# A change to a kernel

A Trainium2 kernel in Tile. Each change is traced through the code before it is run; then its result is given, and at the end why.

## The inputs

From the reference program:

~~~python
D_MODEL = 1024
BATCH = 1
SEQ = 1024
DEPTH = 2
HEAD_DIM = 64
NSA_HEADS = 8
NSA_GROUPS = 2
NSA_HPG = NSA_HEADS // NSA_GROUPS
CMP_BLOCK = 32
CMP_STRIDE = 16
CMP_HIDDEN = 256
SEL_BLOCK = 64
N_SEL = 8
WINDOW = 512
FORCE_BONUS = 1e4
DSA_HEADS = 8
IDX_HEADS = 4
IDX_DIM = 64
DSA_TOPK_MAX = 256
Q_BLOCK = 128
N_BUCKETS = 32
T5_MAX_DIST = 128
N_ATTN_HEADS = NSA_HEADS + DSA_HEADS
LRU_WIDTH = 512
LRU_BLOCKS = 8
LRU_BLOCK_DIM = LRU_WIDTH // LRU_BLOCKS
CONV_WIDTH = 4
LRU_C = 8.0
MLSTM_HEADS = 4
MLSTM_DIM = 128
MLSTM_WIDTH = MLSTM_HEADS * MLSTM_DIM
MLSTM_CHUNK = 64
PLE_DIM = 256
RMS_EPS = 1e-6
NEG = -1e30
N_EVEN = (DEPTH + 1) // 2
N_ODD = DEPTH // 2
NSA_WIDTH = NSA_HEADS * HEAD_DIM
DSA_WIDTH = DSA_HEADS * HEAD_DIM
NSA_KV = NSA_GROUPS * HEAD_DIM
ATTN_SPLITS = (NSA_WIDTH, 6 * NSA_KV, 3 * NSA_HEADS, NSA_WIDTH,
               DSA_WIDTH, HEAD_DIM, HEAD_DIM, IDX_HEADS * IDX_DIM, IDX_DIM, IDX_HEADS, DSA_WIDTH)
ATTN_IN = sum(ATTN_SPLITS)
~~~

The reference program's inputs, by name, type and shape:

~~~text
x: float32 [1, 1024, 1024]
p: float32 [2, 1, 1024, 256]
norm_g: float32 [2, 1024]
final_g: float32 [1024]
ple_w: float32 [2, 256, 1024]
ple_gate_w: float32 [2, 1024, 1024]
t5_table: float32 [32, 16]
attn_w_in: float32 [1, 1024, 3292]
attn_w_out: float32 [1, 1024, 1024]
cmp_pos_k: float32 [1, 32, 64]
cmp_w1_k: float32 [1, 2048, 256]
cmp_w2_k: float32 [1, 256, 64]
cmp_pos_v: float32 [1, 32, 64]
cmp_w1_v: float32 [1, 2048, 256]
cmp_w2_v: float32 [1, 256, 64]
rec_w_in: float32 [1, 1024, 3592]
rec_w_out: float32 [1, 1024, 1024]
lru_conv_w: float32 [1, 4, 512]
lru_conv_b: float32 [1, 512]
lru_wa: float32 [1, 8, 64, 64]
lru_ba: float32 [1, 512]
lru_wx: float32 [1, 8, 64, 64]
lru_bx: float32 [1, 512]
lru_lambda: float32 [1, 512]
mlstm_conv_w: float32 [1, 4, 1024]
mlstm_conv_b: float32 [1, 1024]
mlstm_b_i: float32 [1, 4]
mlstm_b_f: float32 [1, 4]
~~~

## The kernel

This version passes the check below. Parts that the changes do not touch are left out, as marked.

~~~python
import math
from contextlib import ExitStack
import numpy as np
import concourse.bass as bass
import concourse.tile as tile
from concourse import mybir
from concourse._compat import with_exitstack
F32 = mybir.dt.float32
F32R = mybir.dt.float32r
BF = mybir.dt.bfloat16
I32 = mybir.dt.int32
AF = mybir.ActivationFunctionType
OP = mybir.AluOpType
AX = mybir.AxisListType
S = 1024
D = 1024
KT = 8
NT = 8
BIG = 1e30
INF = 3e38
AHEAD, MID = 6, 2
STEPS = (2, 3)
BURST = 2000
WARM = 14
LOAD, PREP, POST = 1, 5, 10
LB = 5
GAP = 6
FIRST = 5
FILL = (0,) * 8 + (2, 2, 2, 2, 1)
LATE = ()
PT = 6
LATER = ((0, 30), (80, 30))
DELAY = (7, 4)
HOLD = {1: 4, 2: 5}
PRI = 0
TINY = 1.1754943508222875e-38
EPS = 1e-6
C_ID, C_W, C_CM, C_FORCE, C_ANY, C_TRI, C_LAST, C_MLC, C_END = 0, 128, 512, 640, 768, 769, 897, 1025, 1153
def rd(ap):
    return ap.bitcast(F32)
class Pinned:
    def __init__(self, tc, eng):
        self.tc, self.eng = tc, eng
    def __getattr__(self, name):
        def call(*args, **kw):
            return self.tc.keep_in_program_order(getattr(self.eng, name)(*args, **kw))
        return call
@with_exitstack
def trunk_kernel(ctx: ExitStack, tc: tile.TileContext, a, out):
    nc = tc.nc
    T, V, A, G = nc.tensor, nc.vector, nc.scalar, nc.gpsimd
    const = ctx.enter_context(tc.tile_pool(name="const", bufs=1))
    wq = nc.gpsimd
    h1 = ctx.enter_context(tc.tile_pool(name="h1", bufs=8))
    dram = ctx.enter_context(tc.tile_pool(name="dram", bufs=1, space=bass.MemoryType.DRAM))
    def wide(pool, shape, dt=F32, name="wide"):
        return pool.tile(list(shape), dt, name=name, tag="wide")
    def tmp(dt=F32, name="tmp", shape=(128, 512)):
        return tmpp.tile(list(shape), dt, name=name, tag="tmp")
    def mm2(name="mm2"):
        return psum.tile([128, 1024], F32, name=name, tag="mm", bufs=2)
    def mm1(name="mm1"):
        return psum.tile([128, 512], F32, name=name, tag="m1", bufs=3)
    def mmn(name):
        return psum.tile([128, 512], F32, name=name, tag="n1", bufs=1)
    scopes = {}
    def enter(name, **kw):
        scopes[name] = ExitStack()
        return scopes[name].enter_context(tc.tile_pool(name=name, reuse_waits="tile", **kw))
    def leave(*names):
        for n in names:
            scopes.pop(n).close()
    l0 = enter("l0", bufs=1)
    psum = enter("ps0", bufs=1, space=bass.MemoryType.PSUM)
    xp = enter("xp", bufs=1)
    rel = enter("rel", bufs=4)
    bigp = enter("big", bufs=7)
    wts, stage = enter("wts", bufs=3), 3
    small = enter("small", bufs=1)
    tmpp = enter("tmp0", bufs=5)
    def big(dt=F32, name="big", shape=(128, 1024)):
        return bigp.tile(list(shape), dt, name=name, tag="big")
    def key(dt=F32R, name="key"):
        return l0.tile([128, 1024], dt, name=name, tag="key", bufs=5)
    cst = const.tile([128, 128], F32, name="cst")
    cst0 = l0.tile([128, C_TRI - C_W], F32, name="cst0")
    ident = cst[:, C_ID:C_ID + 128]
    gn = const.tile([128, 3, KT], F32, name="gn")
    ones = const.tile([128, 1], F32, name="ones")
    V.memset(ones, 1.0)
    zero = const.tile([128, 1], F32, name="zero")
    V.memset(zero, 0.0)
    junkc = const.tile([128, 1], F32, name="junkc")
    lo, hi = slice(0, 64), slice(64, 128)
    def split(h, l, src, eng=V):
        A.activation(h, src, AF.Copy)
        eng.tensor_tensor(l, src, rd(h), op=OP.subtract)
    HALF = (slice(0, 512), slice(512, 1024))
    def square_sum(x, acc):
        sq = tmp(name="sq")[:, :x.shape[1]]
        A.activation(sq, x, AF.Square)
        if acc is None:
            return sq
        V.tensor_tensor(sq, acc, sq, OP.add)
        return sq
    def rstd(parts, table):
        ps = mmn("ps_ss")
        T = Pinned(tc, nc.tensor)
        n = parts[0].shape[1] // 128
        for t in range(n):
            for j, acc in enumerate(parts):
                T.matmul(ps[:, t:t + 1], acc[:, t * 128:(t + 1) * 128], ones, start=j == 0, stop=j == len(parts) - 1)
        v = small.tile([128, 3, n], F32, name="rs", bufs=2)
        V.tensor_scalar(v[:, 0], ps[:, :n], 1.0 / D, EPS, op0=OP.mult, op1=OP.add)
        if table:
# ... lines 116 to 121 left out
        for _ in range(1 if table else 3):
# ... lines 123 to 126 left out
    def along(v):
        r = mmn("ps_rs")
        for t in range(v.shape[1]):
            T.matmul(r[:, t * 128:(t + 1) * 128], v[:, t:t + 1].to_broadcast([128, 128]), ident, start=True, stop=True)
        return r
    def halves(pool, name):
        w = [wide(pool, (128, 2, 2, 512), F32R, name) for _ in range(KT // 2)]
        return [(w[k // 2][:, k % 2, 0], w[k // 2][:, k % 2, 1]) for k in range(KT)]
    def scaled(x, g, k, h, l):
        A.activation(h, x, AF.Copy, scale=gn[:, g, k:k + 1])
        V.scalar_tensor_tensor(l, x, gn[:, g, k:k + 1], rd(h), op0=OP.mult, op1=OP.subtract)
    def norms(acc, cols, rows, i, table=False, later=0):
        c = rstd(acc, table)
        V.tensor_copy(cols[:, i * 4:i * 4 + 4], c)
        with tc.high_priority(offset=-later):
            A.activation(rows[:, HALF[i]], along(c), AF.Copy)
    def weights(src, shape, dst=None, space=None):
        a, b = shape
        wh, wl = dst or (wts.tile([128, 1024], F32R, name="wh", tag="wh"),
                         wts.tile([128, 1024], F32R, name="wl", tag="wl"))
        step = max(1, 512 // b)
        for i in range(0, a, step):
            m = min(step, a - i) * b
            w = space or wts.tile([128, 512], F32, name="w", tag="w", bufs=stage)
            wq.dma_start(w[:, :m].rearrange("p (a b) -> p a b", b=b), src[:, i:min(a, i + step)])
            split(wh[:, i * b:i * b + m], wl[:, i * b:i * b + m], w[:, :m], G)
        return [(wh[:, i * b:i * b + b], wl[:, i * b:i * b + b]) for i in range(a)]
    def mm3(ps, wh, wl, xh, xl, first, last):
        T.matmul(ps, wh, xh, start=first, stop=False)
        T.matmul(ps, wh, xl, start=False, stop=False)
        T.matmul(ps, wl, xh, start=False, stop=last)
    def proj(src, X, nk=KT, w=None):
        w = w or weights(src, (nk, 128))
        ps = mm2("ps_proj")
        for c, sl in enumerate(HALF):
            for k in range(nk):
                mm3(ps[:, sl], *w[k], *X[c][k], k == 0, k == nk - 1)
        return ps
    def tokens(X, t, k):
        sl = slice(t % 4 * 128, t % 4 * 128 + 128)
        h, l = X[t // 4][k]
        return h[:, sl], l[:, sl]
    def pair(dt=F32R, n=("kh", "kl")):
        return big(dt, n[0]), big(dt, n[1])
    def times_norm(ps, scale=1.0):
        for sl in HALF:
            t = tmp(name="pn")
            V.scalar_tensor_tensor(t, ps[:, sl], scale, nrow[:, sl], op0=OP.mult, op1=OP.mult)
            yield sl, t
    def stack_q(ps, dst):
        for sl, t in times_norm(ps):
            for e in range(2):
                own, oth = slice(e * 64, e * 64 + 64), slice(64 - e * 64, 128 - e * 64)
                A.activation(dst[e][own, sl], t[own], AF.Copy)
                V.tensor_tensor(dst[e][oth, sl], t[own], rd(dst[e][own, sl]), OP.subtract)
    def stack_k(t, own, kh, kl):
        oth = slice(64 - own.start, 128 - own.start)
        A.activation(kh[own], t[own], AF.Copy)
        A.activation(kh[oth], t[own], AF.Copy)
        V.tensor_tensor(kl[own], t[own], rd(kh[own]), OP.subtract)
        V.tensor_tensor(kl[oth], t[own], rd(kh[own]), OP.subtract)
    def stack_hl(t, own, k, A=A, V=V):
        oth = slice(64 - own.start, 128 - own.start)
        A.activation(k[own], t[own], AF.Copy)
        V.tensor_tensor(k[oth], t[own], rd(k[own]), OP.subtract)
    nc.sync.dma_start(gn, a["gn"])
    nc.gpsimd.dma_start(cst, a["cst"][:, :C_W])
    wbx = xp.tile([128, 4224], F32R, name="wbx", tag="x")
    wb = []
    ncol = const.tile([128, NT], F32, name="ncol")
    nrow = const.tile([128, S], F32, name="nrow")
    A.activation(ncol[:, :1], zero, AF.Sqrt)
    X = [halves(h1, "x0") for _ in range(2)]
    xin, win = [], []
    def load_x(i, k):
        x = key(F32, "x") if len(xin) < 5 else big(name="x")
        xin.append(x.rearrange("p (a b) -> p a b", a=2))
        for j in range(0, 2, 1 if len(xin) == 1 else 2):
            m = 1 if len(xin) == 1 else 2
            nc.sync.dma_start(xin[-1][:, j:j + m], a["x"][k + j:k + j + m, :, HALF[i]].rearrange("k p s -> p k s"))
    def load_wb(w, n):
        w = w[:, :n * 348].rearrange("p (a b) -> p a b", a=n)
        nc.scalar.dma_start(w, a["wb"][:, len(win):len(win) + n, :])
        win.extend(w[:, j] for j in range(n))
    load_x(0, 0)
    for j in range(2):
        load_wb(wts.tile([128, 512], F32, name="w", tag="w", bufs=stage), 1)
    load_x(0, 2)
    load_wb(small.tile([128, 1024], F32, name="wb", tag="bt"), 2)
    load_x(0, 4)
    load_wb(big(name="wb"), 2)
    load_x(0, 6)
    load_wb(big(name="wb"), 2)
    for k in range(0, KT, 2):
        load_x(1, k)
    idle = rel.tile([128, 512], BF, name="idle", tag="relu")
    V.memset(idle, 0.0)
    ps = mmn("ps_idle")
    for _ in range(WARM):
        T.matmul(ps, idle[:, :128], idle, start=True, stop=True)
    PV, PA, PG = Pinned(tc, V), Pinned(tc, A), Pinned(tc, G)
    part = lambda i, k: xin[4 * i + k // 2][:, k % 2]
    def scale_tile(i, k):
        h, l = X[i][k]
        PA.activation(h, part(i, k), AF.Copy, scale=gn[:, 0, k:k + 1])
        PV.scalar_tensor_tensor(l, part(i, k), gn[:, 0, k:k + 1], rd(h), op0=OP.mult, op1=OP.subtract)
    def square(i, k, acc):
        sq = tmp(name="sq")
        PA.activation(sq, part(i, k), AF.Square)
        if acc is not None:
            PV.tensor_tensor(sq, acc, sq, OP.add)
        return sq
    for k in range(KT):
        b = wbx[:, k * 696:k * 696 + 696] if k < 6 else big(F32R, "wb")
        wb.append((b[:, :348], b[:, 348:696]))
        PA.activation(wb[k][0], win[k], AF.Copy)
        PG.tensor_tensor(wb[k][1], win[k], rd(wb[k][0]), op=OP.subtract)
        scale_tile(0, k)
    acc = None
    for k in range(KT):
        acc = square(0, k, acc)
        scale_tile(1, k)
    norms([acc], ncol, nrow, 0, True)
    acc = None
    for k in range(KT):
        acc = square(1, k, acc)
    norms([acc], ncol, nrow, 1, True)
    def fetched(c):
        wh, wl = (wts.tile([128, 1024], F32R, name=n, tag=n) for n in ("wh", "wl"))
        parts = []
        for i in range(2):
            sl = slice(i * 512, i * 512 + 512)
            w = wts.tile([128, 512], F32, name="w", tag="w", bufs=stage)
            PG.dma_start(w.rearrange("p (a b) -> p a b", b=128), a["wa"][c][:, i * 4:i * 4 + 4])
            def part(w=w, sl=sl):
                PA.activation(wh[:, sl], w, AF.Copy)
                PG.tensor_tensor(wl[:, sl], w, rd(wh[:, sl]), op=OP.subtract)
            parts.append(part)
        return [(wh[:, k * 128:k * 128 + 128], wl[:, k * 128:k * 128 + 128]) for k in range(KT)], parts
    def prefetch(c):
        w, parts = fetched(c)
        for f in parts:
            f()
        return w
    PG.dma_start(cst0, a["cst"][:, C_W:C_TRI])
    wi3 = [prefetch(c) for c in range(3)]
    tok = l0.tile([128, NT, 348], F32, name="tok")
    gate, wi = tok[:, :, 320:344], tok[:, :, 344:]
    banks = [m[:, sl] for m in (mm2("ps_tok"), mm2("ps_tok")) for sl in HALF] + [mm1("ps_tok") for _ in range(3)]
    for t in range(NT):
        ps = banks[t] if t < 7 else mm2("ps_tok")
        for k in range(KT):
            mm3(ps[:, :348], *tokens(X, t, k), *wb[k], k == 0, k == KT - 1)
        A.activation(tok[:, t], ps[:, :348], AF.Copy, scale=ncol[:, t:t + 1])
    A.activation(gate, gate, AF.Sigmoid)
    A.activation(junkc, gate[:, NT - 1, :1], AF.Exp)
    V.tensor_scalar(wi, wi, 0.0625, None, op0=OP.mult)
    sm = small.tile([128, 288], F32, name="sm")
    nc.sync.dma_start(sm, a["sm"])
    pos, w2 = sm[:, :32].rearrange("p (a b) -> p a b", a=2), sm[:, 32:288].rearrange("p (a b c) -> p a b c", a=2, b=2)
    t5 = tmp(name="t5", shape=(96, 32))
    nc.sync.dma_start(t5, a["t5"])
    tb = small.tile([96, 16], F32, name="tb")
    tbb = small.tile([97, 16], BF, name="tbb")
    tbp = small.tile([96, 16], BF, name="tbp")
    ohb = small.tile([97, 2, 383], BF, name="ohb", tag="bt")
    nc.gpsimd.dma_start(ohb, a["oh"])
    V.memset(tbb[96:97], BIG)
    V.tensor_tensor(tb, t5[:, 16:], t5[:, :16], OP.subtract)
    for c in range(3):
        V.tensor_copy(tbp, tb)
        V.tensor_copy(tbb[c * 32:c * 32 + 32], tbp[c * 32:c * 32 + 32])
        V.tensor_tensor(tb, tb, tbp, OP.subtract)
    bd = dram.tile([16, 128, 385], F32, name="bd")
    bd1 = dram.tile([16, 384], F32, name="bd1")
    ps = mm1("ps_b")
    T.matmul(ps[:16, :383], tbb, ohb[:, 1], start=True, stop=True)
    brow = tmp(name="brow", shape=(16, 384))
    A.activation(brow[:, :383], ps[:16, :383], AF.Copy)
    nc.sync.dma_start(bd1[:, :383], brow[:, :383])
    for g in range(0, 16, 4):
        nc.scalar.dma_start(bd[g:g + 4, :, :383].rearrange("h p c -> p h c"),
                          bd1[g:g + 4, :383].unsqueeze(0).to_broadcast([128, 4, 383]))
    biasc = l0.tile([128, 8, 120], F32, name="biasc")
    G.memset(biasc[:, :, :48], 0.0)
    G.memset(biasc[:, :, 63:], BIG)
    ps = mm1("ps_bc")
    for i in range(15):
        c = i - 8
        T.matmul(ps[:, i * 16:(i + 1) * 16], ohb[:, 0, 96 - 16 * c:224 - 16 * c], tbb, start=True, stop=True)
    for j, h in enumerate((0, 2, 1, 3)):
        A.activation(biasc[:, j:8:4, 48:63], ps[:, :240].rearrange("p (j h) -> p h j", h=16)[:, h:8:4], AF.Copy)
    chunks = list(range(7, 23)) + [3, 4, 6, 5]
    got = []
    qi = []
    for c in range(2):
        q2 = pair(n=("qi", "qi"))
        stack_q(proj(None, X, w=wi3[c]), q2)
        qi += q2
        got.append(fetched(chunks[c]))
        for f in got[c][1]:
            f()
    ps = proj(None, X, w=wi3[2])
    ki, kb = pair(), key()
    for sl, t in times_norm(ps):
        stack_k(t, lo, ki[0][:, sl], ki[1][:, sl])
        stack_hl(t, hi, kb[:, sl])
    ps_first = mm2("ps_proj")
    def first_projection():
        for c, sl in enumerate(HALF):
            for k in range(KT):
                mm3(ps_first[:, sl], *got[0][0][k], *X[c][k], k == 0, k == KT - 1)
                yield
    T = Pinned(tc, nc.tensor)
    between = first_projection()
    for _ in range(3):
        next(between)
    xall = xp.tile([128, 4224], F32, name="xall", tag="x")
    mall = l0.tile([128, 4224], BF, name="mall")
    xs, ms = {}, {}
    POOL = ()
    for t in range(2, NT):
        n = 128 * (t + 1)
        xs[t] = xall[:, 64 * t * (t + 1) - 384:64 * t * (t + 1) - 384 + n]
        ms[t] = mall[:, 64 * t * (t + 1) - 384:64 * t * (t + 1) - 384 + n]
        for h in range(4):
            for c in range(0, n, 512):
                m = min(512, n - c)
                ps = mm1("ps_idx")
                for i in range(2):
                    T.matmul(ps[:, :m], qi[h][:, t * 128:(t + 1) * 128], ki[i][:, c:c + m], start=i == 0, stop=i == 1)
                x = xs[t][:, c:c + m]
                e = V
                r = rel.tile([128, 512], F32, name="relu", tag="relu")
                PA.activation(r[:, :m], ps[:, :m], AF.Relu)
                if h == 0:
                    e.tensor_scalar(x, r[:, :m], wi[:, t, 0:1], None, op0=OP.mult)
                else:
                    e.scalar_tensor_tensor(x, r[:, :m], wi[:, t, h:h + 1], x, op0=OP.mult, op1=OP.add)
            next(between, None)
        if t == 3:
            got.append(fetched(chunks[2]))
# ... lines 369 to 371 left out
    T = nc.tensor
    qd = dram.tile([4, NT, 64, 2, 4, 128], F32, name="qd")
    zd = dram.tile([8, 128, S], F32, name="zd")
    ks, kw = [key(), key()], [key(), key()]
    def keys_of_groups(t, dst, sl):
        stack_hl(t, lo, dst[0][:, sl])
        stack_hl(t, hi, dst[1][:, sl])
    w1 = [[], []]
    def load_w1(w, tiles):
        for v in tiles:
            m = v.shape[1] // 256
            v = v.rearrange("p (a b) -> p a b", b=256)
            nc.sync.dma_start(v, a["w1"][w][:, len(w1[w]):len(w1[w]) + m, :])
            w1[w] += [v[:, i] for i in range(m)]
    def small_tiles():
        return [rel.tile([128, 512], F32, name="w1", tag="relu") for _ in range(4)]
    def weight_tiles():
        return [rd(wts.tile([128, 1024], F32R, name="w1", tag=n)[:]) for n in ("wh", "wl")]
    load_w1(0, small_tiles())
    ACT_T = (2, 5, 7)
    thr = const.tile([128, 6], F32, name="thr")
    for t in range(2, NT):
        V.memset(thr[:, t - 2:t - 1], 128 * (t + 1) - (511.5 if t in ACT_T else 255.5))
    cnt = const.tile([128, 6], F32, name="cnt")
    pre = const.tile([128, 6], I32, name="pre")
    cand = const.tile([128, 6], I32, name="cand")
    ncand = const.tile([128, 6], F32, name="ncand")
    keep = const.tile([128, 6], I32, name="keep")
    kth = const.tile([128, 6], F32, name="kth")
    junk = xp.tile([128, 1024], BF, name="junk")
    junka = xp.tile([128, 1024], mybir.dt.int8, name="junka")
    equal = const.tile([128, 1], F32, name="equal")
    PA.activation(equal, zero, AF.Sign)
    V.tensor_scalar(equal, equal, -1.0, 1.0, op0=OP.mult, op1=OP.add)
    bigc = const.tile([128, 1], F32, name="bigc")
    V.memset(bigc, BIG)
    def count(x, thresh, op, dst):
        PV.tensor_scalar(junk[:, :x.shape[1]], x, thresh, None, op0=op, op1=OP.add, accum_out=dst)
    def search_step(bit, fill):
        PV.tensor_scalar(cand, pre, 1 << bit, None, op0=OP.bitwise_xor)
        for t in range(2, NT):
            j = slice(t - 2, t - 1)
# ... lines 414 to 418 left out
        for f in fill:
            f()
        PV.tensor_tensor(keep, cnt, thr, OP.is_le)
        PV.copy_predicated(pre, keep, cand)
    def search_end():
        PV.tensor_scalar(ncand, pre.bitcast(F32), -1.0, None, op0=OP.mult)
        PV.tensor_tensor(kth, pre.bitcast(F32), ncand, OP.max)
        PV.tensor_scalar(kth, kth, TINY, None, op0=OP.is_ge)
        PV.tensor_tensor(kth, kth, pre.bitcast(F32), OP.mult)
    def choose(t):
        j = slice(t - 2, t - 1)
        n = 128 * (t + 1)
        w = big(name="tk")
        if t in ACT_T:
            k = kth[:, j]
            PV.tensor_scalar(w[:, :n], xs[t], k, INF, op0=OP.is_lt, op1=OP.mult)
            PV.tensor_tensor_reduce(w[:, :n], w[:, :n], xs[t], 1.0, INF, OP.add, OP.min, k)
        else:
            k = pre[:, j].bitcast(F32)
        PA.activation(junka[:, :n], xs[t], AF.Sign, bias=k, scale=-1.0, accum_out=cnt[:, j])
        PV.tensor_scalar(junk[:, :n], xs[t], k, None, op0=OP.is_equal)
        rank = w
        PV.tensor_tensor_scan(rank[:, :n], junk[:, :n], zero.to_broadcast([128, n]), 0.0, op0=OP.add, op1=OP.max)
        PV.scalar_tensor_tensor(cnt[:, j], rank[:, n - 1:n], equal, cnt[:, j], op0=OP.mult, op1=OP.add)
        PV.tensor_scalar(cnt[:, j], cnt[:, j], 0.5, 256.0 - n / 2, op0=OP.mult, op1=OP.add)
        PV.scalar_tensor_tensor(rank[:, :n], rank[:, :n], cnt[:, j], junk[:, :n], op0=OP.is_le, op1=OP.mult)
        PV.scalar_tensor_tensor(xs[t], xs[t], k, rank[:, :n], op0=OP.is_gt, op1=OP.add)
        A.activation(ms[t], xs[t], AF.Identity, bias=bigc, scale=-BIG)
    def store_q(c, q2, t0, n):
        for i in range(2):
            for e in range(2):
                nc.sync.dma_start(qd[c // 2, t0:t0 + n, :, i, (c % 2) * 2 + e, :].rearrange("t d q -> d t q"),
                                  rd(q2[i][e * 64:e * 64 + 64, :n * 128]).rearrange("d (t q) -> d t q", t=n))
    def half_proj(ps, w, i, out):
        for k in range(KT):
            mm3(ps, *w[k], *X[i][k], k == 0, k == KT - 1)
        V.tensor_tensor(out, ps, nrow[:, HALF[i]], OP.mult)
    def q_done(c, t):
        q2 = pair(n=("qst", "qst"))
        PA.activation(q2[0], t, AF.Copy)
        G.tensor_tensor(q2[1], t, rd(q2[0]), op=OP.subtract)
        store_q(c, q2, 0, NT)
    def z_done(c, t, part):
        PA.activation(t, t, AF.Silu)
        nc.sync.dma_start(zd[c, :, part], t)
    for t in range(2, NT):
        count(xs[t], 0.0, OP.is_ge, cnt[:, t - 2:t - 1])
    PV.tensor_scalar(pre, cnt, 255.5, -1.0, op0=OP.is_lt, op1=OP.mult)
    bits = list(range(30, -1, -1))
    ends = [[2], [7], [6], [5], [4, 3]]
    todo = []
    def evacuated(c, ps, part):
        t = big(name="qz")
        if c < 15:
            PV.scalar_tensor_tensor(t, ps, -0.125, nrow, op0=OP.mult, op1=OP.mult)
            return [lambda: q_done(c - 7, t)]
        PV.tensor_tensor(t[:, part], ps[:, part], nrow[:, part], OP.mult)
        return [lambda: z_done(c - 15, t[:, part], part)]
    for n, c in enumerate(chunks[:16]):
        part = slice(0, 512 if c in LATE else S)
        if c in LATE:
            ps = mm2("ps_z")
            for k in range(KT):
                mm3(ps[:, part], *got[n][0][k], *X[0][k], k == 0, k == KT - 1)
        else:
            ps = proj(None, X, w=got[n][0]) if n else ps_first
# ... lines 485 to 505 left out
    def blocks_of(w, ps):
        src = []
        for g in range(2):
            own = slice(g * 64, g * 64 + 64)
            k2 = big(name="kc2")
            PV.tensor_tensor(k2[lo], ps[own], nrow[own], OP.mult)
            PA.activation(k2[hi, :1023], k2[lo, 1:], AF.Copy)
            src.append(k2)
        for q in range(2):
            bt = big(name="blk")
            b = bt.rearrange("p (l g c) -> p l g c", l=8, g=2)
            PV.memset(b[:, :, :, 63:], 0.0)
            for g in range(2):
                k2 = src[g][:]
                win = bass.AP(tensor=k2.tensor, offset=k2.offset + q * 16, ap=[k2.ap[0], [2, 8], [16, 63]])
                PV.tensor_tensor(b[:, :, g, :63], win,
                                pos[:, w, q * 8:q * 8 + 8].unsqueeze(2).to_broadcast([128, 8, 63]), OP.add)
            blk[w].append(bt)
    kcs = l0.tile([128, 128], F32R, name="kcs")
    vc2 = l0.tile([128, 2, 128], F32, name="vc2")
    G.memset(vc2[lo, :, 64:], 0.0)
    G.memset(vc2[hi, :, :64], 0.0)
    def hidden(w):
        ps = mm1("ps_hid")
        for j in range(16):
            T.matmul(ps[:, :256], blk[w][j // 8][:, (j % 8) * 128:(j % 8) * 128 + 128], w1[w][j],
                     start=j == 0, stop=j == 15)
        return ps
    def compress(w, ps):
        hid = tmp(name="hid", shape=(128, 256))
        PA.activation(hid, ps[:, :256], AF.Tanh, scale=0.5)
        PV.scalar_tensor_tensor(hid, hid, 1.0, ps[:, :256], op0=OP.add, op1=OP.mult)
        yield
        pt = mm1("ps_hidt")
# ... lines 540 to 544 left out
        ps = mm1("ps_cmp")
        if w == 0:
            for c in range(2):
                T.matmul(ps[:64, :128], w2[:, 0, c, :], hidt[:, c, :], start=c == 0, stop=c == 1)
            stack_hl(ps[:, :128], lo, kcs, PA, PV)
        else:
            for c in range(2):
# ... lines 552 to 555 left out
    def first_keys(w, ps, dst, between=()):
        t = small.tile([128, 512], F32, name="kwp", tag="bt")
        for k in range(KT):
            mm3(ps, *w[k], *X[0][k], k == 0, k == KT - 1)
            for c in between[k:k + 1]:
                next(c, None)
        PV.tensor_tensor(t, ps, nrow[:, HALF[0]], OP.mult)
        keys_of_groups(t, dst, HALF[0])
    ps = proj(None, X, w=got[16][0])
# ... lines 565 to 569 left out
    ps = proj(None, X, w=got[17][0])
    load_w1(0, weight_tiles())
    blocks_of(1, ps)
    T = Pinned(tc, nc.tensor)
# ... lines 574 to 585 left out
    T = nc.tensor
# ... lines 587 to 589 left out
    def pieces(src, space=None):
        w = []
        for i in (0, 4):
            v = wts.tile([128, 2, 512], F32R, name="wf", tag="wf", bufs=2)
            w += weights(src[:, i:i + 4], (4, 128), (v[:, 0], v[:, 1]), space if i else None)
        return w
    psum = enter("ps1", bufs=1, space=bass.MemoryType.PSUM)
    wm = cst0[:, :384]
    def scores(t, g, h, q, keys, k0, far, near, scale, vi):
        n = 128 * (t + 1) - k0
        nf = max(0, 128 * (t - 1) - k0)
        L = small.tile([128, 1024], F32, name="L", bufs=LB)
        st = small.tile([128, 4], F32, name="st", bufs=8)
# ... lines 603 to 605 left out
        for c, m in zip(cut, np.diff(cut).tolist()):
            s = psum.tile([128, 512], F32, name="ps_s", tag="s", bufs=4)
# ... lines 608 to 627 left out
    def transposed(L, d, first):
        nk = d["t"] + 1 - d["k0"] // 128
        j = d["h"] % 2
        d["pt"] = []
        for b in range(0, nk, 4):
            m = min(4, nk - b)
            pt = psum.tile([128, 512], F32, name="ps_pt", tag="pt", bufs=3)
            for i in range(m):
                T.transpose(pt[:, i * 128:(i + 1) * 128], L[:, (b + i) * 128:(b + i + 1) * 128], ident)
            p = first["pt"][b // 4] if j else small.tile([128, 2, 512], F32, name="pt", bufs=PT)
            A.activation(p[:, j, :m * 128], pt[:, :m * 128], AF.Copy)
            d["pt"].append(p)
    def weighted(quad, O, last):
        d = quad[0]
        vi, c = d["vi"], 256 if d["vi"] == 4 else 0
        nk = d["t"] + 1 - d["k0"] // 128
        for i in reversed(range(nk)):
            for r in (1, 0):
                T.matmul(O[r * 64:r * 64 + 64, c:c + 256], tok[:, d["k0"] // 128 + i, vi * 64:vi * 64 + 64],
                         quad[2 * r]["pt"][i // 4][:, :, i % 4 * 128:i % 4 * 128 + 128],
                         start=False, stop=last and i == 0, skip_group_check=True)
    def compressed(g, t, q):
        s = psum.tile([128, 512], F32, name="ps_c", tag="s", bufs=4)
# ... lines 651 to 654 left out
        pc = small.tile([128, 4, 64], F32, name="pc")
        st = small.tile([128, 4, 4], F32, name="stc")
# ... lines 657 to 659 left out
        V.tensor_reduce(st[:, 0], pc, AX.X, OP.min)
        G.tensor_tensor(pc, pc, bc(st[:, 0]), op=OP.subtract)
        A.activation(pc, pc, AF.Exp, scale=-1.0)
        if t >= 4:
# ... lines 664 to 673 left out
        else:
            V.tensor_tensor(pc, pc, bc(st[:, 2]), OP.mult)
            V.scalar_tensor_tensor(pc, pc, TINY, pc, op0=OP.is_ge, op1=OP.mult)
            w = small.tile([128, 160], F32, name="imp")
# ... lines 678 to 688 left out
    def compressed_rows(pc):
        pt = psum.tile([128, 512], F32, name="ps_ct", tag="pt", bufs=3)
        for i in range(2):
            T.transpose(pt[:, i * 128:(i + 1) * 128], pc[:, 2 * i:2 * i + 2].rearrange("p h c -> p (h c)"), ident)
        p = small.tile([128, 256], F32, name="pct", bufs=1)
        A.activation(p, pt[:, :256], AF.Copy)
        return p
# ... lines 696 to 698 left out
    def load(p, t):
        u = Block()
        u.t, u.p, u.q = t, p, {}
        for g in (p, 2 + p):
            u.q[g] = small.tile([128, 2, 4, 128], F32R, name="q", bufs=4)
            for e in range(2):
                PS.dma_start(rd(u.q[g][e * 64:e * 64 + 64]), qd[g, t])
        for g in (p, 2 + p):
            if g not in bias:
                bias[g] = small.tile([128, 4, 256], F32, name="bias", bufs=4)
                PS.dma_start(bias[g], bass.AP(tensor=bd.tensor, offset=bd.offset + g * 4 * 128 * 385 + 127,
                                                     ap=[[384, 128], [128 * 385, 4], [1, 256]]))
        u.z = small.tile([128, 4, 128], F32, name="z")
# ... lines 712 to 714 left out
    def prepare(u):
# ... lines 716 to 720 left out
        same = lambda v: v
        u.cmp, sel = compressed(g, t, u.q[g])
        k0 = max(0, t - 4) * 128
        w0 = 0 if t >= 4 else 128
        win, chosen, dsa = [], [], []
        for h in range(4):
            mul = lambda b: gate[:, t, (g * 4 + h) * 3 + b:(g * 4 + h) * 3 + b + 1]
            near = bias[g][:, h, 256 - nn:]
            win.append(dict(g=g, h=h, keys=kw[g], k0=k0, near=near, scale=mul(2), vi=2 + g,
                            far=lambda x, y: (wm[:, w0 + x:w0 + y], same)))
            def sel_mask(near=near):
                nm = small.tile([128, 256], F32, name="nm", bufs=3)
                G.tensor_tensor(blocks(nm[:]), blocks(near),
                                sel[:, nf // 64:n // 64].unsqueeze(2).to_broadcast([128, 4, 64]), op=OP.add)
                return nm
# ... lines 736 to 742 left out
            def top_mask(near=near):
                nm = small.tile([128, 256], F32, name="nm", bufs=3)
                G.tensor_tensor(nm, near, ms[t][:, nf:n], op=OP.add)
                return nm
            dsa.append(dict(g=2 + g, h=h, keys=kb, k0=0, near=top_mask if t >= 2 else near, scale=None, vi=4,
                            far=lambda x, y: (ms[t][:, x:y], same)))
        u.heads = win + dsa + chosen
        for d in u.heads:
            d["t"], d["q"] = t, u.q[d["g"]]
    def begin(u):
        u.O = psum.tile([128, 512], F32, name="ps_o", tag="o", bufs=1)
        T.matmul(u.O[:, :256], vc2[:, u.p], u.cmpt, start=True, stop=False, skip_group_check=True)
    Y = [{}, {}]
    def finish(u):
        c, p = u.t // 4, u.p
        sl = slice(u.t % 4 * 128, u.t % 4 * 128 + 128)
        y = small.tile([128, 4, 128], F32, name="y")
        V.tensor_tensor(y, u.O.rearrange("p (a b) -> p a b", a=4), u.z, OP.mult)
        for i, k in enumerate((2 * p, 4 + 2 * p)):
            if k not in Y[c]:
                Y[c][k] = wide(h1, (128, 2, 2, 512), F32R, "y")
            h, l = Y[c][k][:, :, 0, sl], Y[c][k][:, :, 1, sl]
            A.activation(h, y[:, 2 * i:2 * i + 2], AF.Copy)
            G.tensor_tensor(l, y[:, 2 * i:2 * i + 2], rd(h), op=OP.subtract)
    def attention():
        order = [(p, t) for t in range(NT) for p in range(2)]
        nonlocal T
        T = Pinned(tc, nc.tensor)
        with tc.high_priority(offset=1000):
            blocks = [load(*order[0])]
        fw = pieces(a["wa"][6], small.tile([128, 512], F32, name="fill", bufs=1))
# ... lines 774 to 776 left out
        def projections():
            w = fw
            todo = [(kw, 6, 1), (ks, 5, 1)] + [(None, c, 1) for c in LATE]
            for n, (kind, c, i) in enumerate(todo):
                ps = psum.tile([128, 512], F32, name="ps_fill", tag="pt", bufs=3)
                t = small.tile([128, 512], F32, name="fill", bufs=1)
                for k in range(KT):
                    mm3(ps, *w[k], *X[i][k], k == 0, k == KT - 1)
                    if k < KT - 1:
                        yield
                if kind is None:
                    V.scalar_tensor_tensor(t, ps, 0.5, nrow[:, HALF[i]], op0=OP.mult, op1=OP.mult)
                    A.activation(ps, t, AF.Tanh)
                    V.scalar_tensor_tensor(t, ps, 1.0, t, op0=OP.add, op1=OP.mult)
                    nc.sync.dma_start(zd[c - 15, :, HALF[i]], t)
                else:
                    V.tensor_tensor(t, ps, nrow[:, HALF[i]], OP.mult)
                    keys_of_groups(t, kind, HALF[i])
                for _ in range(GAP):
# ... lines 796 to 802 left out
        def mask(j):
            if j < len(units):
                i, k = units[j]
                d = blocks[i].heads[k]
                if callable(d["near"]):
                    d["near"] = d["near"]()
        mask(0)
        mask(1)
        for j in range(len(units) + AHEAD):
            if j == FIRST:
                T = nc.tensor
# ... lines 814 to 843 left out
        return nonlocal_w[0]
    wq = PS = Pinned(tc, nc.sync)
    first = attention()
    wq = nc.sync
    T = nc.tensor
    leave("ps1", "att", "l0")
    h2 = ctx.enter_context(tc.tile_pool(name="h2", bufs=8, reuse_waits="tile"))
    Y = [[(Y[c][k // 2 * 2][:, k % 2, 0], Y[c][k // 2 * 2][:, k % 2, 1]) for k in range(KT)] for c in range(2)]
    def sub_layer_end(l, Y, xin, consume, first=None):
# ... lines 853 to 860 left out
        pe = ple.tile([128, 2, 2, 2, 512], F32R, name="pe")
        P = [[(pe[:, c, k, 0], pe[:, c, k, 1]) for k in range(2)] for c in range(2)]
# ... lines 863 to 869 left out
        accs = [None, None]
        def gated(c, ps, pp, i, lo, n, acc, last=False):
            x = xo[c][:, i * 512 + lo:i * 512 + lo + n]
            h, l = (rd(v[:, lo:lo + n]) for v in x1[i][c])
            if last:
                s = tmp(name="sg")[:, :n]
# ... lines 876 to 878 left out
                V.tensor_tensor(x, x, s, OP.add)
                return [acc, square_sum(x, None)]
            A.activation(x, ps, AF.Sigmoid)
            V.tensor_tensor(x, pp, x, OP.mult)
            V.tensor_tensor(x, x, h, OP.add)
            V.tensor_tensor(x, x, l, OP.add)
            return square_sum(x, acc)
        def embed(pp, w, i, sl=slice(0, 512)):
            for k in range(2):
                mm3(pp, *w[k], *(x[:, sl] for x in P[i][k]), k == 0, k == 1)
        def gate_sum(ps, w, i, sl=slice(0, 512)):
            for k in range(KT):
                mm3(ps, *w[k], *(x[:, sl] for x in x1[i][k]), k == 0, k == KT - 1)
        def embed_weights(c):
            v = ple.tile([128, 2, 256], F32R, name="wple", bufs=2)
            return weights(a["plew"][l, c], (2, 128), (v[:, 0], v[:, 1]))
        held = {}
        def hold(c):
            dst = None
            if c < 6:
                v = wide(h1, (128, 2, 1024), F32R, "wg")
                dst = v[:, 0], v[:, 1]
            v = ple.tile([128, 2, 256], F32R, name="wheld", bufs=4)
            held[c] = weights(a["plew"][l, c], (2, 128), (v[:, 0], v[:, 1])), weights(a["gatew"][l, c], (KT, 128), dst)
        def both_weights(c):
            return embed_weights(c), weights(a["gatew"][l, c], (KT, 128))
# ... lines 905 to 920 left out
        done, rest = [], []
        def close(i, lo, n, acc):
            steps = consume(i, lo, n, xo, xpair, acc if lo else [acc])
            if l:
                next(steps)
                rest.append(steps)
                return
            with tc.high_priority(offset=-LATER[i][0]):
                next(steps)
                with tc.high_priority(offset=-LATER[i][1]):
                    next(steps, None)
        for i, lo, n in ((0, 0, 512), (1, 0, 512)) if l == 0 else ((0, 0, 512), (1, 0, 256), (1, 256, 256)):
            acc, sl = accs[i][:, lo:lo + n], slice(lo, lo + n)
            cs = (4, 5, 6, 7) if i == 0 else (6, 7, 4, 5)
            for c in cs:
# ... lines 936 to 940 left out
                if rest and c == cs[-1]:
                    next(rest[-1], None)
                acc = gated(c, t[:, :n], pp[:, :n], i, lo, n, acc, c == 5 and lo > 0)
            done.append((i, lo, n, acc))
        close(*done.pop())
        for steps in rest:
            next(steps, None)
    xd = dram.tile([KT, 128, S], F32, name="xd")
    X = []
    def next_layer(i, lo, n, x, xpair, acc):
        X.append(halves(h2, "x1n"))
        for c in range(KT):
            nc.sync.dma_start(xd[c, :, HALF[i]], x[c][:, HALF[i]])
            scaled(x[c][:, HALF[i]], 1, c, *X[i][c])
        c = rstd(acc, False)
        V.tensor_copy(ncol[:, i * 4:i * 4 + 4], c)
        yield
        A.activation(nrow[:, HALF[i]], along(c), AF.Copy)
    wts, stage = enter("wts", bufs=2), 2
    psum = enter("ps2", bufs=1, space=bass.MemoryType.PSUM)
# ... lines 961 to 968 left out
    vx = l1.tile([128, NT, 4, 129], F32, name="vx")
    G.memset(vx[:, :, :, 128:], 1.0)
    lif = l1.tile([128, NT, 8], F32, name="lif")
# ... lines 972 to 978 left out
    for half in range(2):
        for grp in range(2):
            n = 264 - 8 * grp
            for t in range(half * 4, half * 4 + 4):
                ps = mm1("ps_v")
                for k in range(KT):
                    mm3(ps[:, :n], *tokens(X, t, k), *rb[grp][k], k == 0, k == KT - 1)
                A.activation(vx[:, t, 2 - 2 * grp:4 - 2 * grp, :128], ps[:, :256].rearrange("p (h e) -> p h e", h=2),
                             AF.Copy, scale=ncol[:, t:t + 1])
                if grp == 0:
                    V.tensor_scalar(lif[:, t], ps[:, 256:264], ncol[:, t:t + 1], None, op0=OP.mult)
    cst1 = l1.tile([128, C_END - C_TRI], F32, name="cst1")
    nc.sync.dma_start(cst1, a["cst"][:, C_TRI:])
    vec = l1.tile([128, 3, 4], F32, name="vec")
    nc.sync.dma_start(vec, a["vecs"])
    cw = l1.tile([128, 12, 5], F32, name="cw")
    nc.sync.dma_start(cw[:, :4], a["convc"])
    nc.sync.dma_start(cw[:, 4:], a["convd"])
    bif = l1.tile([128, 8], F32, name="bif")
    nc.sync.dma_start(bif, bass.AP(tensor=a["bif"].tensor, offset=a["bif"].offset, ap=[[0, 128], [1, 8]]))
    def softplus_of_minus(f, w):
        V.tensor_scalar(w[:, 0], f, -1.0, None, op0=OP.mult)
# ... lines 1001 to 1013 left out
    QK = 0.25 * 128 ** -0.5
    N32 = NT * 4
    lf = l1.tile([128, NT, 4], F32, name="lf")
    li = l1.tile([128, NT, 4], F32, name="li")
# ... lines 1018 to 1033 left out
    bm = l1.tile([128, 2, N32], F32, name="bm")
    ps = mm1("ps_bm")
    T.matmul(ps[:, :N32], cst1[:, C_TRI - C_TRI:C_TRI - C_TRI + 128], flat(lf), start=True, stop=True)
    V.tensor_copy(bm[:, 0], ps[:, :N32])
    ps = mm1("ps_m")
# ... lines 1039 to 1041 left out
    ps = mm1("ps_last")
    T.matmul(ps[:, :2 * N32], cst1[:, C_LAST - C_TRI:C_LAST - C_TRI + 128], flat(bm), start=True, stop=True)
    lastv = l1.tile([128, 2, N32], F32, name="lastv")
    V.tensor_copy(flat(lastv), ps[:, :2 * N32])
    b_, m_, bl_, ml_ = bm[:, 0], bm[:, 1], lastv[:, 0], lastv[:, 1]
    gt = l1.tile([128, 6, N32], F32, name="gt")
    PREV, U, AS, WK, KEEP, EMN = range(6)
    mp = l1.tile([128, N32], F32, name="mp")
    V.memset(mp[:, :4], 0.0)
    V.tensor_copy(mp[:, 4:], ml_[:, :N32 - 4])
    V.tensor_tensor(gt[:, U], b_, m_, OP.subtract)
    V.tensor_tensor(gt[:, PREV], gt[:, U], mp, OP.add)
    V.tensor_tensor(gt[:, AS], flat(li), b_, OP.subtract)
    V.tensor_tensor(gt[:, WK], bl_, ml_, OP.subtract)
    V.tensor_tensor(gt[:, KEEP], gt[:, WK], mp, OP.add)
    V.tensor_tensor(gt[:, WK], gt[:, WK], gt[:, AS], OP.add)
# ... lines 1058 to 1062 left out
    def rec(dt=F32, name="rec"):
        return rgp.tile([128, 512], dt, name=name, tag="rec", bufs=4)
    def conv(ps, c, half, x):
        w = tmp(name="cin", shape=(128, 515))
        if half:
            V.tensor_tensor(w, ps[:, 509:], nrow[:, 509:], OP.mult)
        else:
            V.memset(w[:, :3], 0.0)
            V.tensor_tensor(w[:, 3:], ps[:, :512], nrow[:, :512], OP.mult)
        A.activation(x, w[:, 3:], AF.Identity, bias=cw[:, c, 4:5], scale=cw[:, c, 3:4])
        for i in range(3):
            V.scalar_tensor_tensor(x, w[:, i:i + 512], cw[:, c, i:i + 1], x, op0=OP.mult, op1=OP.add)
        return x
    s8 = softplus_of_minus(vec[:, 2], l1.tile([128, 5, 4], F32, name="spl"))
    V.tensor_scalar(s8, s8, -8.0, None, op0=OP.mult)
    V.tensor_scalar(vec[:, 1], vec[:, 1], 0.5, None, op0=OP.mult)
    v = rgp.tile([128, 2, 1024], F32R, name="gws")
# ... lines 1080 to 1085 left out
    for c in range(4):
        ps = proj(a["ra"][c], X)
        late = []
        for half, sl in enumerate(HALF):
# ... lines 1090 to 1092 left out
            if half == 0:
                ahead = proj(a["ra"][4 + c], X)
            pg = [mm1("ps_g"), mmn("ps_g") if half else mm1("ps_g")]
            for i in range(2):
                mm3(pg[i], *gws[i * 4 + c], xh, xl, True, True)
            A.activation(r[:, sl], pg[0], AF.Sigmoid, bias=vec[:, 0, c:c + 1])
            late.append(pg[1])
# ... lines 1100 to 1119 left out
    C = l1.tile([128, 4, 129], F32, name="C")
    ht = [wide(h1, (128, 2, S), F32, "ht") for _ in range(2)]
    ht = [ht[c // 2][:, c % 2] for c in range(4)]
    for t in range(NT):
# ... lines 1124 to 1127 left out
        for h in range(4):
            T.matmul(pu[:, h * 128:(h + 1) * 128], col(U, h).to_broadcast([128, 128]), ident, start=True, stop=True)
        e = small.tile([128, 512], F32, name="e", tag="e")
        V.tensor_tensor(h4(e[:]), h4(pu[:]), cst1[:, C_MLC - C_TRI:C_MLC - C_TRI + 128].unsqueeze(1).to_broadcast([128, 4, 128]), OP.add)
# ... lines 1132 to 1134 left out
        for h in range(4):
            T.matmul(pS[:, h * 128:(h + 1) * 128], qk[4 + h][:, sl], qk[h][:, sl], start=True, stop=True)
        V.scalar_tensor_tensor(e, pS, QK, e, op0=OP.mult, op1=OP.mult)
        num = small.tile([128, 4, 129], F32, name="num")
        for p in range(2):
            if t:
                pi = mm1("ps_i")
                for h in (2 * p, 2 * p + 1):
                    o = pi[:, (h % 2) * 256:(h % 2) * 256 + 129]
                    T.matmul(o, qk[h][:, sl], C[:, h], start=True, stop=True)
                    A.activation(num[:, h], o, AF.Copy, scale=col(PREV, h))
            pn = mm1("ps_n")
            for h in (2 * p, 2 * p + 1):
                T.matmul(pn[:, (h % 2) * 256:(h % 2) * 256 + 129], e[:, h * 128:(h + 1) * 128], vx[:, t, h],
                         start=True, stop=True)
            pnv = pn.rearrange("p (h e) -> p h e", h=2)[:, :, :129]
            nv = num[:, 2 * p:2 * p + 2]
# ... lines 1152 to 1155 left out
        d = small.tile([128, 2, 4], F32, name="den")
# ... lines 1157 to 1166 left out
        if t < NT - 1:
# ... lines 1168 to 1170 left out
            kw_ = small.tile([128, 512], F32, name="kw", tag="e")
            V.tensor_tensor(h4(kw_[:]), h4(pk[:]), gt[:, WK, t * 4:t * 4 + 4].unsqueeze(2).to_broadcast([128, 4, 128]), OP.mult)
            for p in range(2):
                pc = mm1("ps_C")
                for h in (2 * p, 2 * p + 1):
                    o = pc[:, (h % 2) * 256:(h % 2) * 256 + 129]
                    T.matmul(o, kw_[:, h * 128:(h + 1) * 128], vx[:, t, h], start=True, stop=True)
                    if t:
                        V.scalar_tensor_tensor(C[:, h], C[:, h], col(KEEP, h), o, op0=OP.mult, op1=OP.add)
# ... lines 1180 to 1183 left out
    Y = [[], []]
# ... lines 1185 to 1203 left out
    leave("tmpo", "small", "tmp2", "l1")
    def finish_all(i, lo, n, x, xpair, acc):
        sl = slice(i * 512 + lo, i * 512 + lo + n)
        v = rstd(acc, sl.stop == S)
        last = sl.stop == S
        mine = (1, 4, 6) if last else (0, 2, 4, 6) if lo == 0 and n < 512 else range(KT)
# ... lines 1210 to 1233 left out
_NAMES = ["x", "p", "gn", "cst", "oh", "sm", "t5", "wa", "wb", "w1", "wo", "plew", "gatew",
# ... lines 1235 to 1260 left out
def _layout(i):
    o = {}
    tiles = lambda w: w.reshape(-1, 128, w.shape[-1])
# ... lines 1264 to 1278 left out
    gates = gates.reshape(-1, 24)
    wb = np.concatenate([cols(896, 128), cols(1152, 128), cols(2392, 64), gates, cols(2776, 4)], 1)
    o["wb"] = tiles(wb).transpose(1, 0, 2)
    o["w1"] = np.stack([i["cmp_w1_k"][0], i["cmp_w1_v"][0]]).reshape(2, 16, 128, 256).transpose(0, 2, 1, 3)
    sm = np.zeros((128, 288), np.float32)
# ... lines 1284 to 1286 left out
    o["t5"] = np.concatenate([np.tile(i["t5_table"], (3, 1)), np.tile(i["t5_table"][31], (96, 1))], 1)
# ... lines 1288 to 1303 left out
def kernel(**inputs):
# ... lines 1305 to 1308 left out
    for name, arr in _layout({k: np.asarray(v) for k, v in inputs.items()}).items():
        arrays[f"in_{name}_dram"] = arr
        aps[name] = nc.dram_tensor(f"in_{name}_dram", arr.shape, mybir.dt.from_np(arr.dtype), kind="ExternalInput").ap()
    out = nc.dram_tensor("out_0_dram", (KT, 128, S), F32, kind="ExternalOutput").ap()
# ... lines 1313 to 1318 left out
~~~

## The check

Each version is built for the chip and then run in the instruction-level simulator with its race detector on. The run must end, and the outputs must be finite and agree with the reference within bounds. A version can fail by a data race, a semaphore race, a deadlock, NaN or inf, wrong values, a read of memory that it has not written, or a refusal by the build. The simulator fills memory that was never written with NaN and refuses most reads of bytes that still belong to an earlier tile. Tile gives a tile its slot at its first write; tiles of one tag take their slots in the order in which the code first writes them, while other ready work may be reordered; a deadlock over slots is found when the kernel is built.

## Change 1, to the kernel above

~~~diff
--- before.py
+++ after.py
@@ -22,6 +22,7 @@
 STEPS = (2, 3)
 BURST = 2000
 WARM = 14
+BRIDGE = 6
 LOAD, PREP, POST = 1, 5, 10
 LB = 5
 GAP = 6
@@ -221,9 +222,9 @@
         load_x(1, k)
     idle = rel.tile([128, 512], BF, name="idle", tag="relu")
     V.memset(idle, 0.0)
-    ps = mmn("ps_idle")
+    ps_idle = mmn("ps_idle")
     for _ in range(WARM):
-        T.matmul(ps, idle[:, :128], idle, start=True, stop=True)
+        T.matmul(ps_idle, idle[:, :128], idle, start=True, stop=True)
     PV, PA, PG = Pinned(tc, V), Pinned(tc, A), Pinned(tc, G)
     part = lambda i, k: xin[4 * i + k // 2][:, k % 2]
     def scale_tile(i, k):
@@ -240,8 +241,11 @@
         b = wbx[:, k * 696:k * 696 + 696] if k < 6 else big(F32R, "wb")
         wb.append((b[:, :348], b[:, 348:696]))
         PA.activation(wb[k][0], win[k], AF.Copy)
-        PG.tensor_tensor(wb[k][1], win[k], rd(wb[k][0]), op=OP.subtract)
+        if k < 4:
+            PG.tensor_tensor(wb[k][1], win[k], rd(wb[k][0]), op=OP.subtract)
         scale_tile(0, k)
+        if k >= 4:
+            PV.tensor_tensor(wb[k][1], win[k], rd(wb[k][0]), OP.subtract)
     acc = None
     for k in range(KT):
         acc = square(0, k, acc)
@@ -270,12 +274,20 @@
         return w
     PG.dma_start(cst0, a["cst"][:, C_W:C_TRI])
     wi3 = [prefetch(c) for c in range(3)]
+    T = Pinned(tc, nc.tensor)
     tok = l0.tile([128, NT, 348], F32, name="tok")
     gate, wi = tok[:, :, 320:344], tok[:, :, 344:]
     banks = [m[:, sl] for m in (mm2("ps_tok"), mm2("ps_tok")) for sl in HALF] + [mm1("ps_tok") for _ in range(3)]
+    for k in range(KT):
+        for t in range(4):
+            mm3(banks[t][:, :348], *tokens(X, t, k), *wb[k], k == 0, k == KT - 1)
+        if k < 2:
+            for _ in range(BRIDGE):
+                T.matmul(ps_idle, idle[:, :128], idle, start=True, stop=True)
+    T = nc.tensor
     for t in range(NT):
         ps = banks[t] if t < 7 else mm2("ps_tok")
-        for k in range(KT):
+        for k in range(KT if t >= 4 else 0):
             mm3(ps[:, :348], *tokens(X, t, k), *wb[k], k == 0, k == KT - 1)
         A.activation(tok[:, t], ps[:, :348], AF.Copy, scale=ncol[:, t:t + 1])
     A.activation(gate, gate, AF.Sigmoid)
~~~

### Trace

1. The hunks, in order.
 - Constants: `BRIDGE = 6` is added. It is a Python number and touches no memory.
 - Warm-up: the tile from `mmn("ps_idle")` is now bound to `ps_idle` instead of `ps`. Its pool tag is `n1` with `bufs=1`, one PSUM bank. The `WARM` = 14 matmuls write it as before.
 - `wb` loop: the low part `wb[k][1]` is still made on GpSimd for k = 0..3. For k = 4..7 it moves to VectorE, issued after `scale_tile(0, k)`.
 - Token projection: `T = Pinned(tc, nc.tensor)` is set after the prefetches. A k-outer loop fills `banks[0..3]`. At k = 0 and k = 1 it issues `BRIDGE` matmuls into `ps_idle` from `idle`. `T` then returns to `nc.tensor`.
 - The old loop's matmul range becomes `range(KT if t >= 4 else 0)`. The activations out of the banks stay.

2. `wb` loop, facts. The high part is `PA.activation(wb[k][0], win[k], AF.Copy)`. At k = 0 the sequence is PA wb high, PG wb low, PA x high, PV x low. At k = 4 it is PA wb high, PA x high, PV x low, PV wb low. At k = 7 it is the same as k = 4. Every `wb[k][1]` is written exactly once, since `k < 4` and `k >= 4` are complementary.
 Does the moved subtraction have legal operands? Its inputs are `win[k]` and `rd(wb[k][0])`, both SBUF float32 views starting at partition 0, and the output is SBUF. Both inputs start in the same quadrant, so the Trainium skill's hazard for VectorE with inputs in different quadrants does not arise. The x low part just before it on VectorE is of the same kind.

3. Slots in `wb`. `win[0]` and `win[1]` are `w` tiles, `win[2..3]` share the `bt` tile, and `win[4..7]` are two `big` tiles. Does `big` with 7 slots still suffice? Of the eight `load_x` tiles five go to `key` and three to `big`. Two `wb` loads and the k = 6, 7 outputs add four, which makes seven. The hunk allocates nothing in `big`, so the count stays at 7 of 7. In order, PV waits on PA for k = 4..7, and PA waits on nothing made by the new instruction. No cycle is formed here.

4. PSUM banks for the k-outer loop. `banks` has two `mm2` tiles of [128, 1024] fp32, 4 KiB each, so their four halves are four whole banks. Three `mm1` tiles make three more, and `n1` one: 2×2 + 3 + 1 = 8 banks.
 Could the four open groups clear one another's written-bits? At k = 0 the first matmul of each t has `start=True`. The Trainium skill's PSUM page gives the cleared region as the 2 KiB bank of the output in the quadrants written. Each t owns a separate bank, so t = 1's start does not touch t = 0's sums. At k = 7 `last` sets `stop`. Each group is 8 × 3 = 24 matmuls, as before.

5. The consuming loop. For t = 0..3 `range(0)` is empty, and `A.activation(tok[:, t], ps[:, :348], ...)` reads `banks[t]`, written by the new loop. For t = 4..6 the matmuls run into `mm1` banks. For t = 7 `mm2("ps_tok")` is a third `mm` tile and needs the first one back after the activations of t = 0 and 1. Those activations need `ncol`, which the two `norms` calls write. So the old chain is norms, then activation, then the slot for t = 7, and it still stands.

6. Lifetime of `idle`. It is a `rel` tile under tag `relu` with 4 slots. It is now read as late as the bridges. The next `relu` tiles are first written in the index loop, later in the code and behind `tok` data, so they can wait for it, and nothing before the bridges wants a `relu` slot. This holds no earlier work.

7. Lifetime of `ps_idle`, with the tag `n1` counted. Before the change its last accessor was warm-up matmul 14. After it, the accessors are 14 warm-up matmuls plus 2 × 6 = 12 bridge matmuls, 26 in all. Between them in code order come the two `norms` calls.
 Each runs `c = rstd(acc, table)`, which allocates `ps = mmn("ps_ss")`, and `along(c)`, which allocates `r = mmn("ps_rs")`. So the first writes in tag `n1` run ps_idle, ps_ss, ps_rs, ps_ss, ps_rs, with one slot. The release of a tile depends on all of its accessors, so the slot passes to the first `ps_ss` only after bridge matmul 12.
 Question: can the bridges run before the first `ps_ss` write? Their data allow it, as they read `idle` alone and write `ps_idle`. Only an ordering constraint could forbid it.

8. The ordering constraint. Inside `rstd` the line is `T = Pinned(tc, nc.tensor)`, followed by the printed matmuls `T.matmul(ps[:, t:t + 1], acc[...], ones, ...)`. `Pinned` passes each instruction through `self.tc.keep_in_program_order(...)`. That call is made on the shared `tc`, so a fresh `Pinned` object does not start a separate order. In the new hunk `T = Pinned(tc, nc.tensor)` is set before the k-outer loop, so the `mm3` calls and the bridges are pinned on TensorE as well.
 The pinned sequence on TensorE is therefore: `rstd` half 0 (four one-column matmuls for one `acc`), `rstd` half 1 (four more), then 12 mm3 matmuls at k = 0, six bridges, 12 mm3 matmuls at k = 1, six bridges, and the rest. The bridges come after the `rstd` matmuls.

9. Closing the loop. The first `rstd` matmul writes `ps_ss` and needs the only `n1` slot. That slot needs the release of `ps_idle`. The release needs the second burst of bridges. Those are pinned behind the first `rstd` matmul. Each edge is printed except the left-out lines of `rstd`, which follow its matmuls and so cannot move the first write of `ps_ss`.
 Can another path break it? The tag has `bufs=1` and no other tile can lend a slot. `high_priority(offset=-later)` in `norms` covers only the row activation, its offset is 0 there, and a priority does not lift a pin. With the 14 warm-up matmuls alone the slot came free early, so the earlier code had no such cycle.

10. Could the fault appear as something else instead? A stale access to `ps_idle` after reuse would need its slot given away before its last accessor, which the release rule excludes. A race needs the instructions to be scheduled at all. The slot allocator finds no ready instruction that frees the slot, so scheduling stops.

11. Weighing. The moved subtraction, the four open groups and the later life of `idle` all close. The reuse of `ps_idle` after two `norms` calls on a one-slot tag, with both sides pinned on TensorE, forms a cycle on every schedule. The forecast is a deadlock over the `n1` slot, found while the kernel is built; a version of `keep_in_program_order` weaker than its name is the remaining doubt.

Verdict before the run: it deadlocks (chance of passing: 5 in 100).

### Result

The version deadlocked.

~~~text
DeadlockException: Deadlock detected!
Tile ps_ss_226 (needed by I-227, InstMatmult from kernel.py::47) is waiting for a slot of tag 'n1' of pool 'ps0' (bufs=1); all of that tag's slots are held by ps_idle_138.
If the tiles on a line above must be live at the same time, raise bufs= for their tag or give some of them another tag.
  line 1325, in kernel: with tile.TileContext(nc) as tc:
~~~

## Trying a fix

Step 9 found it: `ps_ss_226`, first written by matmul I-227, waits for the one `n1` slot held by `ps_idle_138` until the pinned bridges finish. The bridges need a bank outside `n1`; `banks[4]` is already allocated, and t = 4 overwrites it with `start=True`.

~~~diff
--- before.py
+++ after.py
@@ -284,5 +284,5 @@
         if k < 2:
             for _ in range(BRIDGE):
-                T.matmul(ps_idle, idle[:, :128], idle, start=True, stop=True)
+                T.matmul(banks[4], idle[:, :128], idle, start=True, stop=True)
     T = nc.tensor
     for t in range(NT):
~~~

`ps_idle` again ends with its 14 warm-up matmuls, so `n1` is free for `ps_ss`. The 12 bridges write `banks[4]`, the first `m1` tile, which no group has opened yet; its 24 matmuls at t = 4 come later on TensorE and start afresh. The count stays at eight banks. The remaining risk is a second ordering cycle from the pinned loop or the VectorE subtractions, which the first deadlock hid; none shows in the printed lines. Chance of passing: 88 in 100.

The patched version passed the check.

The run confirms that moving the 12 bridges into `banks[4]` clears the deadlock and that it hid no second fault that the check finds; the patched version was not run on a chip. The patch cures the fault for the check and keeps all parts of the change. It gives up one freedom: the t = 4 group, which starts that bank afresh, cannot begin before bridge 12. No other printed line needs the same repair.

## Why change 1 failed

A slot passes on only when its holder's last accessor is done, a rule of Tile's slot allocation. With one slot in the tag, no tile may keep an accessor that is ordered behind the first write of the next tile. Here the order comes from the pins on TensorE in the new loop, which put the bridges behind the matmuls of the two `norms` calls.

In the original kernel, matmul 14 of the warm-up was the last accessor of the tile, so the slot came free before `rstd`.

On a chip. The build stops while the instructions are being ordered, so no program exists and nothing reaches a chip.

The trace in hindsight. The forecast was right. Step 9 decided it, on the release rule of step 7 and the pinned order of step 8. The recount agrees: 14 + 12 = 26 accessors, 4 + 4 `rstd` matmuls, 12 `mm3` matmuls per k.

Step 6 is false in "behind `tok` data" if it is read as a data edge: the first write, `PA.activation(r[:, :m], ps[:, :m], AF.Relu)`, reads `ps_idx`; `wi`, part of `tok`, enters only in the following VectorE operation. What orders that write behind activations into `tok` is the PSUM slots those activations free. Its finding on `idle` stands.

Step 9 is false in "covers only the row activation": `along(c)` is called inside the same `with` block, so the matmuls that write `ps_rs` are covered too. The offset is 0 there, so its finding stands.

Step 9's "Each edge is printed" leaned on the name `keep_in_program_order`, whose body is not printed. The deadlock, and the pass of the patched version with the pins left in place, agree with that reading, which was the doubt left in step 11.

To carry over. When a change adds later uses of a tile in a one-slot tag, list every tile of that tag first written between its old and new last use, and check whether anything, a pin on an engine or a chain of data or slot waits, orders the new uses behind those tiles' first writes.
